# A change to a kernel

A Trainium2 kernel in raw Bass. Each change is traced through the code before it is run; then its result is given, and at the end why.

## The inputs

From the reference program:

~~~python
D_MODEL = 1024
BATCH = 1
SEQ = 256
DEPTH = 1
CONV_CH = 512
CONV_WIDTH = 31
N_HEADS = 8
HEAD_DIM = 64
ATTN_W = N_HEADS * HEAD_DIM
MOBA_BLOCK = 256
MOBA_TOPK = 3
Q_CHUNK = 128
N_EXPERTS = 32
TOP_K = 4
D_FF = D_MODEL
SWIGLU_LIMIT = 7.0
SWIGLU_ALPHA = 1.702
MOE_ROWS = 256
N_IN = 2 * CONV_CH + 3 * ATTN_W + 2 * D_MODEL
EPS = 1e-6
kernel_name = "hybrid_conformer_moba_moe_block"
_drawn_inputs = setup_inputs
def setup_inputs(seed: int = 0) -> dict:
    key = jax.random.key(seed)
    ks = jax.random.split(key, 20)
    L, D, C, A, E, F = DEPTH, D_MODEL, CONV_CH, ATTN_W, N_EXPERTS, D_FF
    n = jax.random.normal
    f32 = jnp.float32
    return {
        "x": n(ks[0], (BATCH, SEQ, D), f32),
        "norm1_g": 1.0 + 0.01 * n(ks[1], (L, D), f32),
        "w_in": n(ks[2], (L, D, N_IN), f32) * D ** -0.5,
        "b_gates": 0.01 * n(ks[3], (L, 2 * D), f32),
        "conv_dw": n(ks[4], (L, CONV_WIDTH, C), f32) * CONV_WIDTH ** -0.5,
        "conv_dw_b": 0.01 * n(ks[5], (L, C), f32),
        "conv_ln_g": 1.0 + 0.01 * n(ks[6], (L, C), f32),
        "conv_ln_b": 0.01 * n(ks[7], (L, C), f32),
        "w_conv_out": n(ks[8], (L, C, D), f32) * C ** -0.5,
        "q_norm_g": 1.0 + 0.01 * n(ks[9], (L, HEAD_DIM), f32),
        "k_norm_g": 1.0 + 0.01 * n(ks[10], (L, HEAD_DIM), f32),
        "w_attn_out": n(ks[11], (L, A, D), f32) * A ** -0.5,
        "w_out": n(ks[12], (L, D, D), f32) * D ** -0.5,
        "norm2_g": 1.0 + 0.01 * n(ks[13], (L, D), f32),
        "w_router": n(ks[14], (L, D, E), f32) * D ** -0.5,
        "b_router": 0.01 * n(ks[15], (L, E), f32),
        "w_up_gate": n(ks[16], (L, E, D, 2 * F), f32) * D ** -0.5,
        "b_up_gate": 0.01 * n(ks[17], (L, E, 2 * F), f32),
        "w_down": n(ks[18], (L, E, F, D), f32) * F ** -0.5,
        "b_down": 0.01 * n(ks[19], (L, E, D), f32),
    }
def setup_inputs(seed=0):
    import zlib
    import numpy as np
    out = dict(_drawn_inputs(seed))
    spreads = {}
    factors = {'norm1_g': 2.987,
     'b_gates': 8.0,
     'conv_dw_b': 8.72,
     'conv_ln_g': 68.217,
     'conv_ln_b': 76.35,
     'q_norm_g': 22.674,
     'k_norm_g': 8.0,
     'b_router': 10.332,
     'b_up_gate': 25.768,
     'b_down': 95.153,
     'norm2_g': 12.052}
    for name, (base, spread) in spreads.items():
        noise = np.random.default_rng([zlib.crc32(name.encode()), seed]).standard_normal(out[name].shape)
        drawn = base * np.exp(spread * noise) if base else spread * noise
        out[name] = __import__('jax').numpy.asarray(drawn.astype(out[name].dtype))
    for name, factor in factors.items():
        out[name] = (out[name] * factor).astype(out[name].dtype)
    return out
~~~

## The kernel

This version passes the check below. Parts that the changes do not touch are left out, as marked.

~~~python
import concourse.bass as bass
from concourse import mybir
from contextlib import ExitStack
F32 = mybir.dt.float32
F32R = mybir.dt.float32r
I32 = mybir.dt.int32
U32 = mybir.dt.uint32
ALU = mybir.AluOpType
ACT = mybir.ActivationFunctionType
AX = mybir.AxisListType
P = 128
T = 256
MT = T // P
D = 1024
KD = D // P
CC = 512
KC = CC // P
TAPS = 31
HEADS = 8
HD = 64
E = 32
TOPK = 4
FF = 1024
LIMIT = 7.0
ALPHA = 1.702
EPS = 1e-6
SLOTS = 64
MAX_TILES = T // SLOTS
ITEMS = TOPK * T // SLOTS + E + 1
T_FIRST, T_EXPERT, T_TILE, T_ORDER = 0, E + 1, E + 1 + ITEMS, E + 1 + 2 * ITEMS
TABLE = T_ORDER + E
WIDE_FIRST, WIDE_EVERY = 3, 4
GROUPS = 9
FAR = 1e30
def hybrid_block(nc, x, norm1_g, w_in, b_gates, conv_dw, conv_dw_b, conv_ln_g, conv_ln_b, w_conv_out,
# ... lines 36 to 38 left out
    with ctx:
        def sb(name, shape, dt=F32):
            return ctx.enter_context(nc.sbuf_tensor(name, shape, dt))
        def sem(name):
            return ctx.enter_context(nc.semaphore(name))
        def sb_placed(name, columns):
            t = sb(name, [P, columns])
            return t, nc.sbuf_base - 4 * columns
        UP_EVEN, EVEN_AT = sb_placed("up_even", KD * 2 * FF)
        UP_ODD, ODD_AT = sb_placed("up_odd", KD * 2 * FF)
        DOWN, DOWN_AT = sb_placed("down", KD * D)
        up = [r[:, :].rearrange("p (k n) -> p k n", k=KD) for r in (UP_EVEN, UP_ODD)]
        down = DOWN[:, :].rearrange("p (k n) -> p k n", k=KD)
        REG_H = sb("reg_h", [P, 2048])
        REG_U = sb("reg_u", [P, 2048])
        REG_E, E_AT = sb_placed("reg_e", 4096)
        REG_R = sb("reg_r", [P, 1152])
        slots = [REG_E[:, :], DOWN[:, 0:4096], DOWN[:, 4096:8192]]
        def part(name, at, column, n):
            return nc.alloc_sbuf_tensor_at(name, [P, n], F32R, offset=at + 4 * column)
        w_lo = [part("w_lo0", E_AT, 0, 4096), part("w_lo1", DOWN_AT, 0, 4096), part("w_lo2", DOWN_AT, 4096, 4096)]
        w_hi = [part("w_hi0", EVEN_AT, 0, 4096), part("w_hi1", EVEN_AT, 4096, 4096)]
        u_r = [part(n, EVEN_AT, 8192 + 2048 * i, 2048)[:, :].rearrange("p (k t) -> p k t", k=KD)
               for i, n in enumerate(("u_hi", "u_lo"))]
        ao_r = [part(n, ODD_AT, 10240 + 1024 * i, 1024)[:, :].rearrange("p (k t) -> p k t", k=KC)
# ... lines 64 to 66 left out
        def tmp(at, n, **kw):
            v = UP_ODD[:, at:at + n]
            return v.rearrange("p (a b) -> p a b", **kw) if kw else v
        gates = tmp(0, 4096, a=16)
        junk = tmp(2048, 1024)
# ... lines 72 to 83 left out
        kT = tmp(14336, 1024, a=KC)
        pT = [tmp(15360 + 384 * i, 384, a=3) for i in range(2)]
        prod = sq[:, 0:2, :]
        hx = REG_H[:, :].rearrange("p (m d) -> p m d", m=MT)
        uT = REG_U[:, :].rearrange("p (k t) -> p k t", k=KD)
        mixT = uT
        u2T = uT
        u2 = REG_E[:, 0:2048].rearrange("p (m d) -> p m d", m=MT)
        bup = REG_E[:, 2048:3072]
        rows = REG_R[0:46, 512:640]
        dwr = REG_R[0:TAPS, 0:512]
        sc = [REG_R[:, 384 * i:384 * i + 384] for i in range(3)]
        junk2 = REG_R[:, 0:1024]
        eq = REG_R[:, 512:768].rearrange("p (m j e) -> p m j e", m=MT, j=TOPK)
        eqg = REG_R[:, 768:1024].rearrange("p (m j e) -> p m j e", m=MT, j=TOPK)
        trow = REG_R[0:1, 640:640 + ITEMS]
        past = REG_R[0:E, 1024:1024 + ITEMS]
        ACT_A, ACT_B, ACT_C, YR = [REG_H[:, 512 * i:512 * i + 512] for i in range(4)]
        actT = REG_U[:, 0:512].rearrange("p (i s) -> p i s", i=4)
        XT = REG_R[:, 0:512].rearrange("p (k s) -> p k s", k=KD)
        hot = REG_R[:, 512:640].rearrange("p (m s) -> p m s", m=MT)
        hotg = REG_R[:, 640:896].rearrange("p (m s) -> p m s", m=MT)
        outs = UP_EVEN[:, 0:2048].rearrange("p (m d) -> p m d", m=MT)
        bdown = sb("bdown", [E, D])
        gT = sb("gates_t", [E, T])
        wr = sb("wr", [P, KD, E])
        ident = sb("ident", [P, P])
        tri = sb("tri", [P, P])
        ones = sb("ones", [P, P])
        iota = sb("iota", [P, T])
        par = sb("par", [P, 46])
        dwT = sb("dwT", [P, KC, TAPS])
# ... lines 116 to 128 left out
        gt4 = sb("gt4", [P, MT, TOPK])
        gate = sb("gate", [P, MT, E])
        msk = sb("msk", [P, MT, E])
        pos = sb("pos", [P, MT, E])
        tcol = sb("tcol", [E, 3])
        wide = sb("wide", [E, 1])
        key = sb("key", [E, 4])
        turn = sb("turn", [E, 1])
        before = sb("before", [E, E])
# ... lines 138 to 142 left out
        pick = sb("pick", [P, E])
        half_of = sb("half_of", [P, P])
        gcur = sb("gcur", [P, MT])
        gslot = sb("gslot", [P, 1])
        bias_r = sb("bias_r", [P, 2, 512], F32R)
        sel = sb("sel", [P, P], F32R)
# ... lines 149 to 153 left out
        bank = [ctx.enter_context(nc.psum_tensor(f"bank{i}", [P, 512], F32)) for i in range(8)]
        HG, HL, GA, YB = bank[0:4]
        S_BANKS, T_BANK, O_BANK = bank[4:6], bank[6], bank[7]
        PAR_BANK, RSTD_BANK = bank[4:6]
# ... lines 158 to 171 left out
        pool_const, qk_scaled, p_scaled = sem("pool_const"), sem("qk_scaled"), sem("p_scaled")
        act_step, dve_step, pool_step = sem("act_step"), sem("dve_step"), sem("pool_step")
# ... lines 174 to 182 left out
        ss2, std2, u2_ready, u2T_ready, v0_ready, expg, tab_ready, gTf, gT_ready, cum_ready = [
            sem(n) for n in ("ss2", "std2", "u2_ready", "u2T_ready", "v0_ready", "expg", "tab_ready", "gTf", "gT_ready", "cum_ready")]
# ... lines 185 to 188 left out
        hot_ready, gathered, xt_ready, hotT_full, scattered, hotT_ready = [
            sem(n) for n in ("hot_ready", "gathered", "xt_ready", "hotT_full", "scattered", "hotT_ready")]
# ... lines 191 to 197 left out
        win = w_in.rearrange("(k p) n -> p k n", p=P)
        stream = [(win[:, :, 512 * i:512 * i + 512], slots[i % 3].rearrange("p (k n) -> p k n", k=KD))
                  for i in range(GROUPS)]
        ATT_W, CONV_W, OUT_W = GROUPS, GROUPS + 1, GROUPS + 2
# ... lines 202 to 206 left out
        for half in range(2):
            stream.append((wout[:, :, 512 * half:512 * half + 512],
                           slots[(OUT_W + half) % 3].rearrange("p (k n) -> p k n", k=KD)))
        def w_parts(i):
            k = stream[i][1].shape[1]
            return [t[:, :].rearrange("p (k n) -> p k n", k=k) for t in (w_hi[i % 2], w_lo[i % 3])]
        def half_cols(w, b):
            n = w.shape[2] // 2
            return w[:, :, b * n:(b + 1) * n]
        def arrived(eng, i):
            eng.wait_ge(slot_in[i % 3], 16 * (i // 3 + (1 if i % 3 else 0)))
        U_XT = 0
        U_G = U_XT + 4
        def group_use(i, b):
            b += 2 * i
            return U_G + b + (b > 15) + (b > 16)
        U_MEAN, U_VAR = U_G + 16, U_G + 18
        U_ATT = U_G + 2 * GROUPS + 2
        U_CONV = U_ATT + 4
        U_OUT = U_CONV + 4
        U_U2T = U_OUT + 4
        U_LOG = U_U2T + 4
        U_TAB = U_LOG + 1
        U_GT = U_TAB + 1
        U_WIDE = U_GT + 1
        U_KEYS = U_WIDE + 1
        U_TURN = U_KEYS + 1
        U_ENDS = U_TURN + 1
        U_ITEMS = U_ENDS + 1
        SCORES = 2
        EXPS = SCORES + 1
        LAST_USE = [group_use(i, 1) for i in range(GROUPS)] + [U_ATT + 3, U_CONV + 3, U_OUT + 1, U_OUT + 3]
        def full(eng, u):
            eng.wait_ge(bank_full[u % 4], u // 4 + 1)
        def freed(eng, u):
            eng.wait_ge(bank_free[u % 4], u // 4 + 1)
        def used(eng, i):
            full(eng, LAST_USE[i])
        @block.sync
        def _(sp):
            for m in range(MT):
                sp.dma_start(hx[:, m, :], x[m * P:(m + 1) * P, :]).then_inc(x_in[m], 16)
            sp.dma_start(dwr, conv_dw).then_inc(par_in, 16)
            sp.dma_start(rows[16:32, :], b_gates.rearrange("(r c) -> r c", c=P)).then_inc(par_in, 16)
            for r, src in ((44, q_norm_g), (45, k_norm_g)):
                sp.dma_start(rows[r:r + 1, :].rearrange("r (h d) -> r h d", h=2),
                             src.rearrange("(r h d) -> r h d", r=1, h=1).to_broadcast([1, 2, HD])).then_inc(par_in, 16)
            def load_up(par_, c, e):
                sp.dma_start(up[par_][:, c, :], w_up_gate[e, c * P:(c + 1) * P, :]).then_inc(up_in[par_][c], 16)
            def load_down(c, e):
                sp.dma_start(down[:, 2 * c:2 * c + 2, :],
                             w_down[e, 2 * c * P:(2 * c + 2) * P, :].rearrange("(r p) n -> p r n", p=P)
                             ).then_inc(down_in[c], 16)
# ... lines 260 to 290 left out
            load_up(1, 4, 1)
            sp.wait_ge(cum_ready, 1)
            with sp.Fori(1, E // 2 - 1) as pair:
                for a in range(2):
# ... lines 295 to 311 left out
            def last_up(t, need):
                for c in range(KD):
                    sp.wait_ge(up_done[c], need)
                    sp.dma_start(up[t % 2][:, c, :],
                                 w_up_gate[bass.ds(expert[t], 1), c * P:(c + 1) * P, :].rearrange("e p n -> p (e n)")
                                 ).then_inc(up_in[t % 2][c], 16)
            def last_down(t, need):
                for c in range(4):
                    sp.wait_ge(down_done[c], need)
                    sp.dma_start(down[:, 2 * c:2 * c + 2, :],
                                 w_down[bass.ds(expert[t], 1), 2 * c * P:(2 * c + 2) * P, :].rearrange(
                                     "e (r p) n -> p (e r) n", p=P)).then_inc(down_in[c], 16)
# ... lines 324 to 334 left out
        def _(pool):
# ... lines 336 to 338 left out
            nc.gpsimd.affine_select(out=ident[:], in_=ones[:], compare_op=ALU.is_equal, fill=0.0,
                                    base=0, pattern=[[-1, P]], channel_multiplier=1).then_inc(pool_const, 1)
            nc.gpsimd.affine_select(out=tri[:], in_=ones[:], compare_op=ALU.is_gt, fill=0.0,
                                    base=0, pattern=[[1, P]], channel_multiplier=-1).then_inc(pool_const, 1)
            nc.gpsimd.iota(iota[:], [[1, T]], base=0, channel_multiplier=0,
                           allow_small_or_imprecise_dtypes=True).then_inc(pool_const, 1)
            nc.gpsimd.iota(dist[:, 0:P], [[-1, P]], base=0, channel_multiplier=1,
                           allow_small_or_imprecise_dtypes=True).then_inc(pool_step, 1)
# ... lines 347 to 349 left out
            nc.gpsimd.affine_select(out=dist[:, 0:P], in_=dist[:, 0:P], compare_op=ALU.is_ge, fill=FAR,
                                    base=0, pattern=[[-1, P]], channel_multiplier=1).then_inc(pool_const, 1)
            nc.gpsimd.affine_select(out=dist[:, P:3 * P], in_=dist[:, P:3 * P], compare_op=ALU.is_ge, fill=FAR,
                                    base=P, pattern=[[-1, T]], channel_multiplier=1).then_inc(pool_const, 1)
            nc.gpsimd.memset(hp, 0.0).then_inc(pool_const, 1)
            nc.gpsimd.iota(exp_col[:, 1:2], [[0, 1]], base=0, channel_multiplier=1,
                           allow_small_or_imprecise_dtypes=True).then_inc(expert_const, 1)
            nc.gpsimd.iota(exp_col[:, 2:3], [[0, 1]], base=0, channel_multiplier=-1,
                           allow_small_or_imprecise_dtypes=True).then_inc(expert_const, 1)
            pool.wait_ge(expert_const, 2)
            nc.gpsimd.tensor_scalar(later[:], exp_col[:, 1:2], 2.0, None, ALU.is_ge).then_inc(expert_const, 1)
            nc.gpsimd.memset(half_of[:], 0.0).then_inc(pool_step, 1)
            pool.wait_ge(pool_step, 5)
            for q in range(4):
                pool.wait_ge(pool_const, 6 + 2 * q)
                nc.gpsimd.tensor_copy(pick[q * E:(q + 1) * E, :], ident[0:E, 0:E]).then_inc(pool_const, 1)
                c = (q % 2) * SLOTS
                pool.wait_ge(pool_const, 7 + 2 * q)
                nc.gpsimd.memset(half_of[q * E:(q + 1) * E, c:c + SLOTS], 1.0).then_inc(pool_const, 1)
            pool.wait_ge(pool_const, 14)
            for i in range(1, len(stream)):
                hi, lo = w_parts(i)
# ... lines 372 to 378 left out
            pool.wait_ge(bias_hi, 1)
            nc.gpsimd.tensor_tensor(bias_r[SLOTS:P], b2[SLOTS:P], bias_r[SLOTS:P].bitcast(F32), ALU.subtract).then_inc(bias_ready, 1)
        @block.scalar
        def _(act):
            steps = [0]
            def step(ins):
                steps[0] += 1
                ins.then_inc(act_step, 1)
                act.wait_ge(act_step, steps[0])
            for r, src, n in ((0, norm1_g, 8), (8, norm2_g, 8), (32, conv_dw_b, 4), (36, conv_ln_g, 4), (40, conv_ln_b, 4)):
                act.dma_start(rows[r:r + n, :], src.rearrange("(r c) -> r c", c=P)).then_inc(par_in, 16)
            act.wait_ge(pool_const, 1)
            step(nc.scalar.activation(st[:, 2:3], epst[:], ACT.Sqrt))
            for m in range(MT):
# ... lines 393 to 401 left out
            def weights_high(i, b):
                arrived(act, i)
                nc.scalar.activation(half_cols(w_parts(i)[0], b), half_cols(stream[i][1], b), ACT.Identity).then_inc(w_hi_ready, 1)
# ... lines 405 to 437 left out
            def gate_bank(b, func):
                u = group_use(5, b)
                full(act, u)
                for c in range(2):
                    k = 2 * b + c
                    ins = nc.scalar.activation(gates[:, k, :], bank[u % 4][:, c * T:(c + 1) * T], func, bias=bgc[:, k:k + 1])
                ins.then_inc(bank_free[u % 4], 1)
# ... lines 445 to 502 left out
            for m in range(MT):
                nc.scalar.activation(u2[:, m, :], hx[:, m, :], ACT.Identity, scale=st[:, 6 + m:7 + m]).then_inc(u2_ready, 1)
            act.wait_ge(v0_ready, 1)
            for m in range(MT):
                ins = nc.scalar.activation(gt4[:, m, :], top[:, m, 0:TOPK], ACT.Exp, bias=st[:, 16 + m:17 + m],
                                           accum_out=st[:, 18 + m:19 + m])
            ins.then_inc(expg, 1)
            act.wait_ge(cum_ready, 1)
            items = act.value_load(cum[0:1, E:E + 1], min_val=1, max_val=ITEMS - 1)
            with act.Fori(0, items) as n:
# ... lines 513 to 528 left out
        def _(dve):
            steps = [0]
            def done(ins):
                steps[0] += 1
                ins.then_inc(dve_step, 1)
                return steps[0]
            def step(ins):
                dve.wait_ge(dve_step, done(ins))
            nc.vector.memset(ys[:].bitcast(F32), 0.0).then_inc(y_ready, 1)
            nc.vector.memset(hotT[:].bitcast(F32), 0.0).then_inc(hotT_ready, 1)
# ... lines 539 to 556 left out
            nc.vector.tensor_tensor(u_r[1], uT, u_r[0].bitcast(F32), ALU.subtract).then_inc(u_lo_ready, 1)
            dve.wait_ge(pool_const, 6)
            for b in range(2):
                for u in (U_G + b, U_G + 2 + b):
# ... lines 561 to 588 left out
            for j in range(4):
                i, m = divmod(j, 2)
                dve.wait_ge(qkT_full, j + 1)
                nc.vector.tensor_scalar((qT, kT)[i][:, :, m * P:(m + 1) * P], bank[4 + j][:].rearrange("p (a b) -> p a b", a=4),
                                        (qg, kg)[i], None, ALU.mult).then_inc(qkT_ready, 1)
            def attention_low(c):
                dve.wait_ge(o_hi, c + 1)
                nc.vector.tensor_tensor(ao_r[1][:, c, :], O_BANK[:, 0:T], ao_r[0][:, c, :].bitcast(F32), ALU.subtract).then_inc(o_read, 1)
            for h in range(HEADS + 1):
                if h < HEADS:
# ... lines 599 to 603 left out
                    nc.vector.scalar_tensor_tensor(s, dist, -slope * HD ** 0.5, S_BANKS[h % 2][:, 0:384],
                                                   ALU.mult, ALU.add).then_inc(s_read, 1)
                    dve.wait_ge(s_read, h + 1)
                    done(nc.vector.reduce_max(mx[:, h % 2, 0:1], s[:, 0:P], AX.X))
                    step(nc.vector.reduce_max(mx[:, h % 2, 1:2], s[:, P:3 * P], AX.X))
                    nc.vector.tensor_scalar(nmx[:, h % 2, :], mx[:, h % 2, :], -HD ** -0.5, None, ALU.mult).then_inc(nmx_ready, 1)
                if h >= 1:
                    g = h - 1
# ... lines 612 to 614 left out
                    s = sc[g % 3]
                    nc.vector.tensor_scalar(s[:, 0:P], s[:, 0:P], rsm[:, g % 2, 0:1], None, ALU.mult).then_inc(p_scaled, 1)
                    nc.vector.tensor_scalar(s[:, P:3 * P], s[:, P:3 * P], rsm[:, g % 2, 1:2], None, ALU.mult).then_inc(p_scaled, 1)
                if h < HEADS:
                    taps(*[early_taps + (TAPS - early_taps) * (h + i) // HEADS for i in range(2)])
# ... lines 620 to 623 left out
            nc.vector.scalar_tensor_tensor(xc, bank[U_MEAN % 4][:, 0:T].unsqueeze(1).to_broadcast([P, KC, T]), -1.0 / CC, cv,
                                           ALU.mult, ALU.add).then_inc(bank_free[U_MEAN % 4], 1)
            freed(dve, U_MEAN)
            nc.vector.tensor_tensor(sq, xc, xc, ALU.mult).then_inc(sqr_ready, 1)
# ... lines 628 to 646 left out
            def mix_low(b):
                dve.wait_ge(mix_hi, b + 1)
                m = slice(2 * b, 2 * b + 2)
                nc.vector.tensor_tensor(u_r[1][:, m, :], mixT[:, m, :], u_r[0][:, m, :].bitcast(F32), ALU.subtract).then_inc(mix_lo, 1)
            for b in range(4):
# ... lines 652 to 655 left out
                nc.vector.tensor_tensor(prod, bank[u % 4][:].rearrange("p (a b) -> p a b", a=2),
                                        gates[:, 2 * b:2 * b + 2, :], ALU.mult).then_inc(bank_free[u % 4], 1)
                freed(dve, u)
                freed(dve, U_ATT + b)
                nc.vector.tensor_tensor(mixT[:, 2 * b:2 * b + 2, :], mixT[:, 2 * b:2 * b + 2, :], prod, ALU.add).then_inc(mix_ready, 1)
                if b >= 1:
                    mix_low(b - 1)
            mix_low(3)
            def add_to_h(n, m):
                u = U_OUT + 2 * n + m
                full(dve, u)
                hs = hx[:, m, n * 512:(n + 1) * 512]
                nc.vector.tensor_tensor(hs, hs, bank[u % 4][:], ALU.add).then_inc(bank_free[u % 4], 1)
            for m in range(MT):
                add_to_h(0, m)
            for m in range(MT):
                add_to_h(1, m)
                for b in range(2):
                    u = U_U2T + 2 * m + b
                    full(dve, u)
                    nc.vector.tensor_tensor(u2T[:, 4 * b:4 * b + 4, m * P:(m + 1) * P],
                                            bank[u % 4][:].rearrange("p (a b) -> p a b", a=4),
                                            g2c[:, 4 * b:4 * b + 4].unsqueeze(2).to_broadcast([P, 4, P]),
                                            ALU.mult).then_inc(bank_free[u % 4], 1)
            dve.wait_ge(std2, 1)
            nc.vector.reciprocal(st[:, 6:8], st[:, 14:16]).then_inc(rstd2, 1)
            dve.wait_ge(rstd2, 1)
            full(dve, U_LOG)
            dve.wait_ge(small_in, 48)
            for m in range(MT):
                ins = nc.vector.scalar_tensor_tensor(lg[:, m, :], bank[U_LOG % 4][:, m * E:(m + 1) * E], st[:, 6 + m:7 + m],
                                                     brt[:], ALU.mult, ALU.add)
            ins.then_inc(bank_free[U_LOG % 4], 1)
            freed(dve, U_LOG)
            for m in range(MT):
                last = done(nc.vector.max(top[:, m, :], lg[:, m, :]))
            dve.wait_ge(dve_step, last)
            nc.vector.tensor_scalar(st[:, 16:18], top[:, :, 0], -1.0, None, ALU.mult).then_inc(v0_ready, 1)
            for m in range(MT):
                last = done(nc.vector.max_index(topi[:, m, :], top[:, m, :], lg[:, m, :]))
            dve.wait_ge(dve_step, last)
            step(nc.vector.tensor_copy(topf[:], topi[:]))
            full_shape = [P, MT, TOPK, E]
            step(nc.vector.tensor_tensor(eq, iota[:, 0:E].unsqueeze(1).unsqueeze(1).to_broadcast(full_shape),
                                         topf[:, :, 0:TOPK].unsqueeze(3).to_broadcast(full_shape), ALU.is_equal))
            nc.vector.tensor_reduce(msk[:], eq.rearrange("p m j e -> p m e j"), AX.X, ALU.add).then_inc(tab_ready, 1)
            dve.wait_ge(expg, 1)
            step(nc.vector.reciprocal(st[:, 18:20], st[:, 18:20]))
            step(nc.vector.tensor_tensor(gt4[:], gt4[:], st[:, 18:20].unsqueeze(2).to_broadcast([P, MT, TOPK]), ALU.mult))
            step(nc.vector.tensor_tensor(eqg, eq, gt4[:].unsqueeze(3).to_broadcast(full_shape), ALU.mult))
            nc.vector.tensor_reduce(gate[:], eqg.rearrange("p m j e -> p m e j"), AX.X, ALU.add).then_inc(gTf, 1)
            full(dve, U_TAB)
            tb = bank[U_TAB % 4]
            cn = tb[0:E, 2 * E:2 * E + 1]
            step(nc.vector.tensor_scalar(tcol[:, 0:1], cn, float(SLOTS), 1.0, ALU.is_gt, ALU.add))
            dve.wait_ge(expert_const, 3)
            nc.vector.tensor_scalar(wide[:], cn, float(SLOTS), later[:], ALU.is_gt, ALU.mult).then_inc(wide_ready, 1)
            step(nc.vector.scalar_tensor_tensor(tcol[:, 1:2], cn, 2.0 * SLOTS, tcol[:, 0:1], ALU.is_gt, ALU.add))
            step(nc.vector.scalar_tensor_tensor(exp_col[:, 0:1], cn, 3.0 * SLOTS, tcol[:, 1:2], ALU.is_gt, ALU.add))
            dve.wait_ge(tab_ready, 1)
            nc.vector.scalar_tensor_tensor(pos[:], tb[:, 0:2 * E].rearrange("p (m e) -> p m e", m=MT), 1.0, msk[:],
                                           ALU.add, ALU.mult).then_inc(bank_free[U_TAB % 4], 1)
            full(dve, U_WIDE)
            w = bank[U_WIDE % 4][0:E, 0:1]
            step(nc.vector.scalar_tensor_tensor(key[:, 0:1], exp_col[:, 1:2], -2.0, w, ALU.add, ALU.subtract))
            step(nc.vector.tensor_scalar(key[:, 1:2], w, float(WIDE_EVERY), WIDE_FIRST + 0.5, ALU.mult, ALU.add))
            step(nc.vector.tensor_scalar(key[:, 2:3], key[:, 1:2], key[:, 0:1], wide[:], ALU.subtract, ALU.mult))
            nc.vector.tensor_tensor(key[:, 3:4], key[:, 2:3], key[:, 0:1], ALU.add).then_inc(bank_free[U_WIDE % 4], 1)
            full(dve, U_GT)
            nc.vector.tensor_copy(gT[:], bank[U_GT % 4][0:E, 0:T]).then_inc(bank_free[U_GT % 4], 1)
            freed(dve, U_WIDE)
            full(dve, U_KEYS)
            step(nc.vector.tensor_scalar(before[:], bank[U_KEYS % 4][0:E, 0:E], key[:, 3:4], None, ALU.is_lt))
            step(nc.vector.tensor_reduce(turn[:], before[:], AX.X, ALU.add))
            nc.vector.tensor_scalar(at_turn[:], iota[0:E, 0:E + 1], turn[:], None, ALU.is_equal).then_inc(bank_free[U_KEYS % 4], 1)
            full(dve, U_TURN)
            nc.vector.tensor_copy(by_turn[:], bank[U_TURN % 4][0:E, 0:2]).then_inc(bank_free[U_TURN % 4], 1)
            full(dve, U_ENDS)
            nc.vector.tensor_scalar(past, iota[0:E, 0:ITEMS], bank[U_ENDS % 4][0:E, 0:1], None, ALU.is_ge).then_inc(bank_free[U_ENDS % 4], 1)
            freed(dve, U_TAB)
            done(nc.vector.tensor_scalar(pos[:], pos[:], -1.0, None, ALU.add))
            full(dve, U_ITEMS)
            ib = bank[U_ITEMS % 4]
            done(nc.vector.tensor_copy(cum[0:1, T_FIRST:T_FIRST + E + 1], ib[0:1, 0:E + 1]))
            done(nc.vector.tensor_copy(cum[0:1, T_EXPERT:T_EXPERT + ITEMS], ib[0:1, 64:64 + ITEMS]))
            done(nc.vector.tensor_copy(cum[0:1, T_ORDER:T_ORDER + E], ib[0:1, 192:192 + E]))
            step(nc.vector.tensor_tensor(trow, iota[0:1, 0:ITEMS], ib[0:1, 128:128 + ITEMS], ALU.subtract))
            nc.vector.tensor_scalar(cum[0:1, T_TILE:T_TILE + ITEMS], trow, MAX_TILES - 1.0, None, ALU.min).then_inc(cum_ready, 1)
            dve.wait_ge(cum_ready, 1)
            dve.wait_ge(pool_const, 14)
            def build(n):
                e = dve.value_load(cum[0:1, bass.ds(n + T_EXPERT, 1)], min_val=0, max_val=E - 1)
                j = dve.value_load(cum[0:1, bass.ds(n + T_TILE, 1)], min_val=0, max_val=MAX_TILES - 1)
                slot = iota[:, bass.ds(j * SLOTS, SLOTS)]
                for m in range(MT):
                    nc.vector.tensor_scalar(hot[:, m, :], slot, pos[:, m, bass.ds(e, 1)], None, ALU.is_equal).then_inc(hot_ready, 1)
                for m in range(MT):
                    place = pos[:, m, bass.ds(e, 1)]
                    nc.vector.tensor_scalar(hotg[:, m, :].rearrange("p (r s) -> p r s", r=2),
                                            slot.unsqueeze(1).to_broadcast([P, 2, SLOTS]),
                                            place, None, ALU.is_equal).then_inc(hot_ready, 1)
                    nc.vector.tensor_scalar(gcur[:, m:m + 1], gate[:, m, bass.ds(e, 1)], 1.0, None, ALU.mult).then_inc(hot_ready, 1)
                nc.vector.tensor_scalar(sel[:], half_of[:], pick[:, bass.ds(e, 1)], None, ALU.mult).then_inc(hot_ready, 1)
            def gathered_to_xt(n):
                dve.wait_ge(gathered, n + 1)
                nc.vector.tensor_tensor(XT, GA[:].rearrange("p (k s) -> p k s", k=KD),
                                        g2c.unsqueeze(2).to_broadcast([P, KD, SLOTS]), ALU.mult).then_inc(xt_ready, 1)
            build(0)
            dve.wait_ge(seeded, 1)
            nc.vector.memset(ACT_C[:, 0:1], 0.0).then_inc(h_free, 1)
            gathered_to_xt(0)
            items = dve.value_load(cum[0:1, E:E + 1], min_val=1, max_val=ITEMS - 1)
            with dve.Fori(0, items) as n:
                dve.wait_ge(scattered, n + 1)
                nc.vector.tensor_copy(hotT[:], GA[:, 0:T].rearrange("p (m t) -> p m t", m=MT)).then_inc(moe_step, 1)
                nc.vector.tensor_copy(gslot[:], GA[:, T:T + 1]).then_inc(hotT_ready, 1)
                build(n + 1)
                dve.wait_ge(up_done[KD - 1], n + 1)
                nc.vector.tensor_scalar(ACT_A, HG[:], LIMIT, None, ALU.min).then_inc(clip_ready, 1)
                nc.vector.tensor_scalar(ACT_C, HL[:], LIMIT, -LIMIT, ALU.min, ALU.max).then_inc(h_free, 1)
                dve.wait_ge(clip_ready, n + 1)
                dve.wait_ge(h_free, n + 2)
                nc.vector.scalar_tensor_tensor(ACT_C, ACT_C, 1.0, ACT_A, ALU.add, ALU.mult).then_inc(moe_step, 1)
                dve.wait_ge(moe_step, 2 * n + 2)
                dve.wait_ge(sigm_ready, n + 1)
# ... lines 781 to 784 left out
                for half in range(2):
                    r = slice(half * SLOTS, (half + 1) * SLOTS)
                    ins = nc.vector.tensor_tensor(ys[SLOTS:P, half, :], YR[r, :], ys[0:SLOTS, half, :].bitcast(F32), ALU.subtract)
                ins.then_inc(y_ready, 1)
            dve.wait_ge(scattered, items + 1)
# ... lines 790 to 792 left out
        def _(pe):
            mm = nc.tensor.matmul
            def claim(u):
                if u >= 4:
                    freed(pe, u - 4)
            def product(o, lhs, rhs, n):
                for k in range(n):
                    ins = mm(o, lhs(k), rhs(k), start=(k == 0), stop=(k == n - 1))
                return ins
            pe.wait_ge(pool_const, 1)
            for m in range(MT):
                pe.wait_ge(x_in[m], 16)
# ... lines 805 to 818 left out
            ins.then_inc(rstd_row, 1)
            def product3(o, lhs, rhs, n, before=None):
                for k in range(n):
                    if before:
                        before(k)
                    for i, (a, b) in enumerate(((0, 0), (0, 1), (1, 0))):
                        ins = mm(o, lhs(a, k), rhs(b, k), start=(k == 0 and i == 0), stop=(k == n - 1 and i == 2))
                return ins
            def split(i, b):
                pe.wait_ge(w_lo_ready, 2 * (i - 1) + b + 1)
            def channel_group_bank(i, b, after=None):
                split(i, b)
                w = w_parts(i)
# ... lines 832 to 854 left out
            for b in range(2):
                channel_group_bank(1, b)
            def token_group(i, base, before=None):
                w = w_parts(i)
                for b in range(2):
                    split(i, b)
                    for m in range(MT):
                        u = base + m
                        if b == 0:
                            claim(u)
                        ins = product3(bank[u % 4][:, b * T:(b + 1) * T], lambda a, k: u_r[a][:, k, m * P:(m + 1) * P],
                                       lambda a, k: w[a][:, k, b * T:(b + 1) * T], KD, before if b == 0 and m == 0 else None)
                        if b == 1:
                            ins.then_inc(bank_full[u % 4], 1)
            for i in range(2, 5):
                token_group(i, U_G + 2 * i)
            def head(h):
                q0 = (h % 2) * HD
                return slice(q0, q0 + HD), h // 2
            def scores(h):
                r, c = head(h)
                if h < 2:
                    pe.wait_ge(qkT_ready, 4)
                else:
                    pe.wait_ge(s_read, h - 1)
                s = S_BANKS[h % 2]
                mm(s[:, 0:P], qT[r, c, 0:P], kT[r, c, 0:P], start=True, stop=True)
                mm(s[:, P:3 * P], qT[r, c, P:T], kT[r, c, :], start=True, stop=True).then_inc(s_full, 1)
            def transposed_probs(h):
                pe.wait_ge(p_scaled, 2 * h + 2)
                if h >= 1:
                    pe.wait_ge(t_read, h)
                for j in range(3):
                    ins = nc.tensor.transpose(T_BANK[:, j * P:(j + 1) * P], sc[h % 3][:, j * P:(j + 1) * P], ident[:])
                ins.then_inc(t_full, 1)
            def attend(h):
                r, c = head(h)
                pe.wait_ge(t_read, h + 1)
                if h % 2 == 0 and h >= 2:
                    pe.wait_ge(o_read, h // 2)
                p = pT[h % 2]
                v = [vv[:, m, h * HD:(h + 1) * HD] for m in range(MT)]
                mm(O_BANK[r, 0:P], v[0], p[:, 0, :], start=True, stop=True)
                mm(O_BANK[r, P:T], v[0], p[:, 1, :], start=True, stop=False)
                mm(O_BANK[r, P:T], v[1], p[:, 2, :], start=False, stop=True).then_inc(pv_done, 1)
            def qk_transposes():
                pe.wait_ge(qk_scaled, 2)
                for j in range(4):
                    i, m = divmod(j, 2)
                    for c in range(KC):
                        ins = nc.tensor.transpose(bank[4 + j][:, c * P:(c + 1) * P], (qn, kn)[i][:, m, c * P:(c + 1) * P], ident[:])
                    ins.then_inc(qkT_full, 1)
# ... lines 907 to 931 left out
            def branch(i, base, src, b):
                if b % 2 == 0:
                    split(i, b // 2)
                w = w_parts(i)
                u = base + b
                claim(u)
                for c in range(2):
                    ch = 2 * b + c
                    ins = product3(bank[u % 4][:, c * T:(c + 1) * T], lambda a, k: w[a][:, k, ch * P:(ch + 1) * P],
                                   lambda a, k: src[a][:, k, :], KC)
                ins.then_inc(bank_full[u % 4], 1)
# ... lines 943 to 949 left out
            def transpose_h(m):
                freed(pe, U_OUT + m)
                freed(pe, U_OUT + 2 + m)
                for b in range(2):
                    u = U_U2T + 2 * m + b
                    claim(u)
                    for j in range(4):
                        k = 4 * b + j
                        ins = nc.tensor.transpose(bank[u % 4][:, j * P:(j + 1) * P], hx[:, m, k * P:(k + 1) * P], ident[:])
                    ins.then_inc(bank_full[u % 4], 1)
            def logits(m):
                for b in range(2):
                    freed(pe, U_U2T + 2 * m + b)
                return product(bank[U_LOG % 4][:, m * E:(m + 1) * E], lambda k: u2T[:, k, m * P:(m + 1) * P], lambda k: wr[:, k, :], KD)
            w = w_parts(OUT_W + 1)
            for b in range(2):
                split(OUT_W + 1, b)
            for m in range(MT):
                u = U_OUT + 2 + m
                claim(u)
                for b in range(2):
                    ins = product3(bank[u % 4][:, b * T:(b + 1) * T], lambda a, k: u_r[a][:, k, m * P:(m + 1) * P],
                                   lambda a, k: w[a][:, k, b * T:(b + 1) * T], KD)
                    if b == 1:
                        ins.then_inc(bank_full[u % 4], 1)
                    elif m == 1:
                        transpose_h(0)
            pe.wait_ge(small_in, 48)
            claim(U_LOG)
            logits(0)
            transpose_h(1)
            def seed(j):
                return mm(acc[j][:], ident[:], hx[:, j // 2, j % 2 * 512:(j % 2 + 1) * 512], start=True, stop=False, skip_group_check=True)
            seed(0)
            logits(1).then_inc(bank_full[U_LOG % 4], 1)
            seed(1)
            seed(2)
            pe.wait_ge(tab_ready, 1)
            claim(U_TAB)
            tb = bank[U_TAB % 4]
            mm(tb[:, 0:E], tri[:], msk[:, 0, :], start=True, stop=True)
            mm(tb[:, E:2 * E], ones[:], msk[:, 0, :], start=True, stop=False)
            mm(tb[:, E:2 * E], tri[:], msk[:, 1, :], start=False, stop=True)
            mm(tb[0:E, 2 * E:2 * E + 1], msk[:, 0, :], ones[:, 0:1], start=True, stop=False)
            mm(tb[0:E, 2 * E:2 * E + 1], msk[:, 1, :], ones[:, 0:1], start=False, stop=True).then_inc(bank_full[U_TAB % 4], 1)
            pe.wait_ge(wide_ready, 1)
            claim(U_WIDE)
            mm(bank[U_WIDE % 4][0:E, 0:1], tri[0:E, 0:E], wide[:], start=True, stop=True).then_inc(bank_full[U_WIDE % 4], 1)
            pe.wait_ge(gTf, 1)
            claim(U_GT)
            for m in range(MT):
                ins = mm(bank[U_GT % 4][0:E, m * P:(m + 1) * P], gate[:, m, :], ident[:], start=True, stop=True)
            ins.then_inc(bank_full[U_GT % 4], 1)
            freed(pe, U_WIDE)
            claim(U_KEYS)
            mm(bank[U_KEYS % 4][0:E, 0:E], key[:, 3:4].to_broadcast([E, E]), ident[0:E, 0:E], start=True, stop=True).then_inc(bank_full[U_KEYS % 4], 1)
            freed(pe, U_KEYS)
            claim(U_TURN)
            o = bank[U_TURN % 4]
            mm(o[0:E, 0:1], at_turn[:, 0:E], exp_col[:, 0:1], start=True, stop=True)
            mm(o[0:E, 1:2], at_turn[:, 0:E], exp_col[:, 2:3], start=True, stop=False)
            mm(o[0:E, 1:2], at_turn[:, 1:E + 1], exp_col[:, 1:2], start=False, stop=True).then_inc(bank_full[U_TURN % 4], 1)
            freed(pe, U_TURN)
            claim(U_ENDS)
            tiles, jump = by_turn[:, 0:1], by_turn[:, 1:2]
            mm(bank[U_ENDS % 4][0:E, 0:1], tri[0:E, 0:E], tiles, start=True, stop=False)
            mm(bank[U_ENDS % 4][0:E, 0:1], ident[0:E, 0:E], tiles, start=False, stop=True).then_inc(bank_full[U_ENDS % 4], 1)
            claim(U_ITEMS)
            ib = bank[U_ITEMS % 4]
            mm(ib[0:1, 0:E + 1], tiles, tri[0:E, 0:E + 1], start=True, stop=True)
            mm(ib[0:1, 192:192 + E], exp_col[:, 1:2], at_turn[:, 0:E], start=True, stop=True)
            freed(pe, U_ENDS)
            mm(ib[0:1, 64:64 + ITEMS], jump, past, start=True, stop=True)
            mm(ib[0:1, 128:128 + ITEMS], tiles, past, start=True, stop=True).then_inc(bank_full[U_ITEMS % 4], 1)
            def scatter():
                for m in range(MT):
                    for half in range(2):
                        ins = mm(acc[2 * m + half][:], hotT[:, m, :], ys[:, half, :], start=False, stop=False, skip_group_check=True)
                ins.then_inc(scattered, 1)
            def gather(n):
                pe.wait_ge(hot_ready, 7 * n + MT)
                for k in range(KD):
                    for m in range(MT):
                        ins = mm(GA[:, k * SLOTS:(k + 1) * SLOTS], u2[:, m, k * P:(k + 1) * P], hot[:, m, :],
                                 start=(m == 0), stop=(m == MT - 1))
                ins.then_inc(gathered, 1)
            seed(3).then_inc(seeded, 1)
            pe.wait_ge(u2_ready, MT)
            gather(0)
            pe.wait_ge(bias_ready, 1)
            pe.wait_ge(cum_ready, 1)
            places = [(b_[half * SLOTS:(half + 1) * SLOTS, :], (2 * g + half) * 512)
                      for g, b_ in enumerate((HG, HL)) for half in range(2)]
            with pe.Fori(0, E // 2) as pair:
                for a in range(2):
                    e = pe.snap(2 * pair + a)
                    first = pe.value_load(cum[0:1, bass.ds(e, 1)], min_val=0, max_val=ITEMS - 1)
                    end = pe.value_load(cum[0:1, bass.ds(e + 1, 1)], min_val=1, max_val=ITEMS - 1)
                    with pe.Fori(first, end) as n:
                        pe.wait_ge(xt_ready, n + 1)
                        for m in range(MT):
                            nc.tensor.transpose(GA[:, m * P:(m + 1) * P], hotg[:, m, :], ident[:])
                        mm(GA[:, T:T + 1], hotg[:, 0, :], gcur[:, 0:1], start=True, stop=False)
                        mm(GA[:, T:T + 1], hotg[:, 1, :], gcur[:, 1:2], start=False, stop=True)
                        pe.wait_ge(h_free, n + 1)
                        for g, b_ in enumerate((HG, HL)):
                            mm(b_[:], sel[:], bias_r[:, g, :], start=True, stop=False, skip_group_check=True)
                        for k in range(KD):
                            pe.wait_ge(up_in[a][k], 16 * pair + 16)
                            for o, f in places:
                                ins = mm(o, XT[:, k, :], up[a][:, k, f:f + 512], start=False, stop=(k == KD - 1), skip_group_check=True)
                            ins.then_inc(up_done[k], 1)
                            if k == 1:
                                pe.wait_ge(y_ready, n + 1)
                                pe.wait_ge(hotT_ready, n + 1)
                                scatter()
                        gather(n + 1)
                        pe.wait_ge(act_ready, n + 1)
                        for i in range(4):
# ... lines 1069 to 1086 left out
_INS = ["x", "norm1_g", "w_in", "b_gates", "conv_dw", "conv_dw_b", "conv_ln_g", "conv_ln_b", "w_conv_out",
        "q_norm_g", "k_norm_g", "w_attn_out", "w_out", "norm2_g", "w_router", "b_router",
        "w_up_gate", "b_up_gate", "w_down", "b_down"]
def kernel(**inputs):
# ... lines 1091 to 1095 left out
    for name in _INS:
# ... lines 1097 to 1099 left out
        args.append(nc.dram_tensor("in_" + name, a.shape, mybir.dt.from_np(a.dtype), kind="ExternalInput").ap())
    result = nc.dram_tensor("out_0", (T, D), F32, kind="ExternalOutput").ap()
# ... lines 1102 to 1105 left out
~~~

## The check

Each version is built for the chip and then run in the instruction-level simulator with its race detector on. The run must end, and the outputs must be finite and agree with the reference within bounds. A version can fail by a data race, a semaphore race, a deadlock, NaN or inf, wrong values, a read of memory that it has not written, or a refusal by the build. The simulator fills memory that was never written with NaN and refuses most reads of bytes that still belong to an earlier tile.

## Change 1, to the kernel above

~~~diff
--- before.py
+++ after.py
@@ -227,12 +227,12 @@
         U_U2T = U_OUT + 4
         U_LOG = U_U2T + 4
         U_TAB = U_LOG + 1
-        U_GT = U_TAB + 1
-        U_WIDE = U_GT + 1
-        U_KEYS = U_WIDE + 1
-        U_TURN = U_KEYS + 1
-        U_ENDS = U_TURN + 1
-        U_ITEMS = U_ENDS + 1
+        U_WIDE = U_TAB + 2
+        U_GT = U_TAB + 3
+        U_KEYS = U_TAB + 4
+        U_TURN = U_TAB + 6
+        U_ENDS = U_TAB + 7
+        U_ITEMS = U_TAB + 8
         SCORES = 2
         EXPS = SCORES + 1
         LAST_USE = [group_use(i, 1) for i in range(GROUPS)] + [U_ATT + 3, U_CONV + 3, U_OUT + 1, U_OUT + 3]
@@ -680,6 +680,16 @@
             dve.wait_ge(std2, 1)
             nc.vector.reciprocal(st[:, 6:8], st[:, 14:16]).then_inc(rstd2, 1)
             dve.wait_ge(rstd2, 1)
+            def build_hot(slot, e):
+                for m in range(MT):
+                    nc.vector.tensor_scalar(hot[:, m, :], slot, pos[:, m, e], None, ALU.is_equal).then_inc(hot_ready, 1)
+            def build_rest(slot, e):
+                for m in range(MT):
+                    nc.vector.tensor_scalar(hotg[:, m, :].rearrange("p (r s) -> p r s", r=2),
+                                            slot.unsqueeze(1).to_broadcast([P, 2, SLOTS]),
+                                            pos[:, m, e], None, ALU.is_equal).then_inc(hot_ready, 1)
+                    nc.vector.tensor_scalar(gcur[:, m:m + 1], gate[:, m, e], 1.0, None, ALU.mult).then_inc(hot_ready, 1)
+                nc.vector.tensor_scalar(sel[:], half_of[:], pick[:, e], None, ALU.mult).then_inc(hot_ready, 1)
             full(dve, U_LOG)
             dve.wait_ge(small_in, 48)
             for m in range(MT):
@@ -715,6 +725,8 @@
             dve.wait_ge(tab_ready, 1)
             nc.vector.scalar_tensor_tensor(pos[:], tb[:, 0:2 * E].rearrange("p (m e) -> p m e", m=MT), 1.0, msk[:],
                                            ALU.add, ALU.mult).then_inc(bank_free[U_TAB % 4], 1)
+            freed(dve, U_TAB)
+            step(nc.vector.tensor_scalar(pos[:], pos[:], -1.0, None, ALU.add))
             full(dve, U_WIDE)
             w = bank[U_WIDE % 4][0:E, 0:1]
             step(nc.vector.scalar_tensor_tensor(key[:, 0:1], exp_col[:, 1:2], -2.0, w, ALU.add, ALU.subtract))
@@ -723,6 +735,7 @@
             nc.vector.tensor_tensor(key[:, 3:4], key[:, 2:3], key[:, 0:1], ALU.add).then_inc(bank_free[U_WIDE % 4], 1)
             full(dve, U_GT)
             nc.vector.tensor_copy(gT[:], bank[U_GT % 4][0:E, 0:T]).then_inc(bank_free[U_GT % 4], 1)
+            build_hot(iota[:, 0:SLOTS], slice(0, 1))
             freed(dve, U_WIDE)
             full(dve, U_KEYS)
             step(nc.vector.tensor_scalar(before[:], bank[U_KEYS % 4][0:E, 0:E], key[:, 3:4], None, ALU.is_lt))
@@ -732,8 +745,8 @@
             nc.vector.tensor_copy(by_turn[:], bank[U_TURN % 4][0:E, 0:2]).then_inc(bank_free[U_TURN % 4], 1)
             full(dve, U_ENDS)
             nc.vector.tensor_scalar(past, iota[0:E, 0:ITEMS], bank[U_ENDS % 4][0:E, 0:1], None, ALU.is_ge).then_inc(bank_free[U_ENDS % 4], 1)
-            freed(dve, U_TAB)
-            done(nc.vector.tensor_scalar(pos[:], pos[:], -1.0, None, ALU.add))
+            dve.wait_ge(pool_const, 14)
+            build_rest(iota[:, 0:SLOTS], slice(0, 1))
             full(dve, U_ITEMS)
             ib = bank[U_ITEMS % 4]
             done(nc.vector.tensor_copy(cum[0:1, T_FIRST:T_FIRST + E + 1], ib[0:1, 0:E + 1]))
@@ -741,26 +754,17 @@
             done(nc.vector.tensor_copy(cum[0:1, T_ORDER:T_ORDER + E], ib[0:1, 192:192 + E]))
             step(nc.vector.tensor_tensor(trow, iota[0:1, 0:ITEMS], ib[0:1, 128:128 + ITEMS], ALU.subtract))
             nc.vector.tensor_scalar(cum[0:1, T_TILE:T_TILE + ITEMS], trow, MAX_TILES - 1.0, None, ALU.min).then_inc(cum_ready, 1)
-            dve.wait_ge(cum_ready, 1)
-            dve.wait_ge(pool_const, 14)
             def build(n):
                 e = dve.value_load(cum[0:1, bass.ds(n + T_EXPERT, 1)], min_val=0, max_val=E - 1)
                 j = dve.value_load(cum[0:1, bass.ds(n + T_TILE, 1)], min_val=0, max_val=MAX_TILES - 1)
                 slot = iota[:, bass.ds(j * SLOTS, SLOTS)]
-                for m in range(MT):
-                    nc.vector.tensor_scalar(hot[:, m, :], slot, pos[:, m, bass.ds(e, 1)], None, ALU.is_equal).then_inc(hot_ready, 1)
-                for m in range(MT):
-                    place = pos[:, m, bass.ds(e, 1)]
-                    nc.vector.tensor_scalar(hotg[:, m, :].rearrange("p (r s) -> p r s", r=2),
-                                            slot.unsqueeze(1).to_broadcast([P, 2, SLOTS]),
-                                            place, None, ALU.is_equal).then_inc(hot_ready, 1)
-                    nc.vector.tensor_scalar(gcur[:, m:m + 1], gate[:, m, bass.ds(e, 1)], 1.0, None, ALU.mult).then_inc(hot_ready, 1)
-                nc.vector.tensor_scalar(sel[:], half_of[:], pick[:, bass.ds(e, 1)], None, ALU.mult).then_inc(hot_ready, 1)
+                build_hot(slot, bass.ds(e, 1))
+                build_rest(slot, bass.ds(e, 1))
             def gathered_to_xt(n):
                 dve.wait_ge(gathered, n + 1)
                 nc.vector.tensor_tensor(XT, GA[:].rearrange("p (k s) -> p k s", k=KD),
                                         g2c.unsqueeze(2).to_broadcast([P, KD, SLOTS]), ALU.mult).then_inc(xt_ready, 1)
-            build(0)
+            dve.wait_ge(cum_ready, 1)
             dve.wait_ge(seeded, 1)
             nc.vector.memset(ACT_C[:, 0:1], 0.0).then_inc(h_free, 1)
             gathered_to_xt(0)
@@ -984,6 +988,16 @@
             logits(1).then_inc(bank_full[U_LOG % 4], 1)
             seed(1)
             seed(2)
+            def gather_part(k):
+                for m in range(MT):
+                    ins = mm(GA[:, k * SLOTS:(k + 1) * SLOTS], u2[:, m, k * P:(k + 1) * P], hot[:, m, :],
+                             start=(m == 0), stop=(m == MT - 1))
+                return ins
+            def gather(n):
+                pe.wait_ge(hot_ready, 7 * n + MT)
+                for k in range(KD):
+                    ins = gather_part(k)
+                ins.then_inc(gathered, 1)
             pe.wait_ge(tab_ready, 1)
             claim(U_TAB)
             tb = bank[U_TAB % 4]
@@ -1003,12 +1017,18 @@
             freed(pe, U_WIDE)
             claim(U_KEYS)
             mm(bank[U_KEYS % 4][0:E, 0:E], key[:, 3:4].to_broadcast([E, E]), ident[0:E, 0:E], start=True, stop=True).then_inc(bank_full[U_KEYS % 4], 1)
+            pe.wait_ge(hot_ready, MT)
+            pe.wait_ge(u2_ready, MT)
+            freed(pe, U_U2T + 1)
+            for k in range(3):
+                gather_part(k)
             freed(pe, U_KEYS)
             claim(U_TURN)
             o = bank[U_TURN % 4]
             mm(o[0:E, 0:1], at_turn[:, 0:E], exp_col[:, 0:1], start=True, stop=True)
             mm(o[0:E, 1:2], at_turn[:, 0:E], exp_col[:, 2:3], start=True, stop=False)
             mm(o[0:E, 1:2], at_turn[:, 1:E + 1], exp_col[:, 1:2], start=False, stop=True).then_inc(bank_full[U_TURN % 4], 1)
+            gather_part(3)
             freed(pe, U_TURN)
             claim(U_ENDS)
             tiles, jump = by_turn[:, 0:1], by_turn[:, 1:2]
@@ -1018,6 +1038,7 @@
             ib = bank[U_ITEMS % 4]
             mm(ib[0:1, 0:E + 1], tiles, tri[0:E, 0:E + 1], start=True, stop=True)
             mm(ib[0:1, 192:192 + E], exp_col[:, 1:2], at_turn[:, 0:E], start=True, stop=True)
+            gather_part(4)
             freed(pe, U_ENDS)
             mm(ib[0:1, 64:64 + ITEMS], jump, past, start=True, stop=True)
             mm(ib[0:1, 128:128 + ITEMS], tiles, past, start=True, stop=True).then_inc(bank_full[U_ITEMS % 4], 1)
@@ -1026,16 +1047,10 @@
                     for half in range(2):
                         ins = mm(acc[2 * m + half][:], hotT[:, m, :], ys[:, half, :], start=False, stop=False, skip_group_check=True)
                 ins.then_inc(scattered, 1)
-            def gather(n):
-                pe.wait_ge(hot_ready, 7 * n + MT)
-                for k in range(KD):
-                    for m in range(MT):
-                        ins = mm(GA[:, k * SLOTS:(k + 1) * SLOTS], u2[:, m, k * P:(k + 1) * P], hot[:, m, :],
-                                 start=(m == 0), stop=(m == MT - 1))
-                ins.then_inc(gathered, 1)
+            for k in range(5, KD):
+                ins = gather_part(k)
+            ins.then_inc(gathered, 1)
             seed(3).then_inc(seeded, 1)
-            pe.wait_ge(u2_ready, MT)
-            gather(0)
             pe.wait_ge(bias_ready, 1)
             pe.wait_ge(cum_ready, 1)
             places = [(b_[half * SLOTS:(half + 1) * SLOTS, :], (2 * g + half) * 512)
~~~

### Trace

1. The hunks in order.
- Use numbers are renumbered, altering the banks of GT, KEYS, TURN, ENDS and ITEMS.
- `build_hot` and `build_rest` are defined (`hot`, `hotg`, `gcur`, `sel`, `hot_ready`).
- The `pos` minus 1 moves up, with `freed(dve, U_TAB)`, and becomes a `step`.
- `build_hot(iota[:, 0:SLOTS], slice(0, 1))` goes after the GT copy.
- `build_rest` with the same arguments goes after `past`, with the `pool_const` 14 wait. The old `pos` lines leave.
- `build(n)` calls the two helpers. `build(0)` leaves, and the `cum_ready` wait moves below the definitions.
- PE gets `gather_part` and an earlier `gather`.
- Parts 0-2 of GA go after KEYS, part 3 after TURN, part 4 inside ITEMS, and parts 5-7 with the `gathered` increment before `seed(3)`. `gather(0)` and its late `u2_ready` wait leave.

2. Use numbers. U_G=4, U_ATT=4+18+2=24, U_CONV=28, U_OUT=32, U_U2T=36, U_LOG=40, U_TAB=41. New: WIDE=43 (bank 3), GT=44 (bank 0), KEYS=45 (bank 1), TURN=47 (bank 3), ENDS=48 (bank 0), ITEMS=49 (bank 1). Uses 42 and 46, both bank 2, are skipped. Does a skipped use break the counting of `u // 4 + 1`? Bank 0 needs 11, 12, 13 for 40, 44, 48. Bank 1 needs 11, 12, 13 for 41, 45, 49. Bank 3 needs 10, 11, 12 for 39, 43, 47. Each use increments once, so every value is reached; bank 2 ends at 10 with use 38 and nobody waits for more.

3. Claims. WIDE waits for 39, GT for 40, KEYS for 41, TURN for 43, ENDS for 44, ITEMS for 45. All are freed by DVE ops that stand before the data PE then needs. GT is now numbered after WIDE, and PE issues WIDE first in both versions. No cycle there.

4. Is GA (bank 2) free when parts 0-2 are written? The new line is `freed(pe, U_U2T + 1)`, which is use 37, bank 1, not bank 2. The last bank 2 use is 38, read by DVE into `u2T`. Earlier on the same queue `logits(1)` runs `freed(pe, U_U2T + 2 * m + b)` with m=1, b=0, which is use 38. That wait closes the bank 2 read; the new one adds nothing.

5. Does the early gather deadlock? PE issues KEYS, then waits for `hot_ready` 2. DVE reaches `build_hot` after WIDE and `full(dve, U_GT)`, both issued by PE before KEYS. ACT increments `u2_ready` before its `v0_ready` wait. All of it can progress.

6. Operands of the early gather. `hot` is columns 512:640 of REG_R, over `eq` (512:768). The reads of `eq` are the `msk` reduction (DVE waited `tab_ready`) and the `eqg` product (stepped). `pos` minus 1 is stepped before `build_hot`, after `freed(dve, U_TAB)` had ordered the previous `pos` write. `u2` is covered by `pe.wait_ge(u2_ready, MT)`. GA groups run one after another, each started and finished before the next, in disjoint 64-column ranges; a later start clears bits of finished groups only, as the Trainium skill's PSUM page says that bits, not data, are cleared.

7. Is item 0 always expert 0, tile 0? `later` is e >= 2, so `wide` is 0 for experts 0 and 1. Their `key[:, 3:4]` is -2 and -1. Other narrow experts hold e-2-w, at least 0 since w counts earlier wide experts from 2 on; wide ones hold at least 3.5. Expert 0 has turn 0, with at least one tile because of the `ALU.add` of 1.0. The constants `iota[:, 0:SLOTS]` and `slice(0, 1)` are right.

8. Counts of `hot_ready`. `build_hot` gives 2, `build_rest` gives 2+2+1=5, total 7. `gather(1)` waits for 9, as before; at n=2 it waits for 16.

9. `build_rest` inputs. `gate` is reduced with `gTf`; PE waits for it, and `full(dve, U_GT)` brings the order back to DVE. That also orders the read of `eqg` (768:1024) before `hotg` (640:896) is written. `pick` and `half_of` have the `pool_const` 14 wait in front.

10. Who writes the bytes of `hotg` between `build_rest` and PE's read? `hotg = REG_R[:, 640:896]`. `trow = REG_R[0:1, 640:640 + ITEMS]`, with ITEMS = 1024/64+32+1 = 49, so partition 0, columns 640:689. The DVE order is now: `past`, `build_rest`, `full(dve, U_ITEMS)`, three copies into `cum`, then `step(nc.vector.tensor_tensor(trow, iota[0:1, 0:ITEMS], ib[0:1, 128:128 + ITEMS], ALU.subtract))`. So `trow` lands on `hotg[0, 0, 0:49]` after it was built. Before the change `build(0)` came after `cum_ready`, when `trow` was dead. `hot` at 512:640 and `past` at 1024:1073 are clear of it. Nothing rebuilds `hotg` before item 0: `build(n + 1)` at n=0 makes item 1 and waits for `scattered` first.

11. What does PE read? At item 0, `nc.tensor.transpose(GA[:, m * P:(m + 1) * P], hotg[:, m, :], ident[:])` with m=0 puts token 0's row into column 0 of `hotT`. Rows 0..48 there now hold `trow`, that is n minus the first item of the current expert: the unclamped tile index of item n, and past the last item n minus the total, growing. If token 0 is routed to expert 0, its place is slot 0 and should be 1; `trow[0]` is 0, so the high half of its contribution is lost. Otherwise the row should be all zero, yet it holds 1, 2 or 3 at every item that is a second or later tile. `scatter()` then adds the high half of the `ys` rows of other tokens' slots to token 0. `gslot` is spoilt too, by `mm(GA[:, T:T + 1], hotg[:, 0, :], gcur[:, 0:1], ...)`, whenever gate[0, 0] is non-zero.

12. Is the damage visible? It needs an expert with more than 64 tokens placed early, or token 0 on expert 0. With `conv_ln_g` times 68 the activations after the norm have a large mean common to all tokens if the left-out activation is one-sided, so expert loads are uneven. The code schedules wide experts from turn 3 on, so an early item such as 4 to 6 would be a second tile. Token 0's row is then off by whole expert outputs of another token. The values stay finite.

13. Is it also a race? Both writes are VectorE's, with several VectorE ops and a wait between, and the skill's page on TensorE calls VectorE's queue strict FIFO. PE reads `hotg` after `xt_ready`, which DVE raises after both writes, and the `trow` write is stepped. A report for an unwaited write after write is possible, less likely than the wrong value.

14. Remaining places. HG and HL for item 0: `h_free` follows the `cum_ready` wait, so the ITEMS reads of bank 1 are done; ENDS is covered by `freed(pe, U_ENDS)`, and bank 3 by `freed(pe, U_TURN)`. The `value_load` calls come after `dve.wait_ge(cum_ready, 1)`.

15. Weighing. Banks, counts and waits hold; the overwrite of `hotg[0, 0, 0:49]` by `trow` happens on every schedule. The forecast is wrong values in the row of token 0, with a write-after-write report as the lesser possibility.

Verdict before the run: it gives wrong values (chance of passing: 8 in 100).

### Result

The version failed with a data race.

~~~text
RaceCondition: Single-core race (core 0)
WRITE(reg_r) without proper synchronization with prior op WRITE(reg_r) which is DVE instruction #276, but this WRITE is only synchronized with DVE instructions through #275.
Prior Instruction I-1516 : DVE TensorScalarPtr wait:S[pool_const]>=14 out=[dt.float32@reg_r_set+640:[[1152, 128], [1, 128]]] in=[dt.float32@iota_set:[[256, 128], [0, 2], [1, 64]], dt.float32@pos_set:[[64, 128], [1, 1]]] op0=AluOpType.is_equal reverse0=False op1=AluOpType.bypass reverse1=False apply_transpose=False is_tensor_scalar_addr=False is_scalar_tensor_tensor=False is_tensor_tensor_scan=False negate_second_output=False  update:S[hot_ready]++1
Current Instruction I-1525 : DVE TensorTensor out=[dt.float32@reg_r_set+640:[[1152, 1], [1, 49]]] in=[dt.float32@iota_set:[[256, 1], [1, 49]], dt.float32@bank1_set+128:[[512, 1], [1, 49]]] op=AluOpType.subtract  update:S[dve_step]++1
~~~

## Trying a fix

Step 10 found this overwrite. I-1516 is `build_rest`'s m=0 write of `hotg` at `reg_r_set+640`; I-1525 is `trow`'s 49 columns there, synchronized only through DVE #275, not #276. A wait would legalise the clobber; `trow` needs its own columns, and those behind `past` are printed-free.

~~~diff
--- before.py
+++ after.py
@@ -97,5 +97,5 @@
         eq = REG_R[:, 512:768].rearrange("p (m j e) -> p m j e", m=MT, j=TOPK)
         eqg = REG_R[:, 768:1024].rearrange("p (m j e) -> p m j e", m=MT, j=TOPK)
-        trow = REG_R[0:1, 640:640 + ITEMS]
+        trow = REG_R[0:1, 1024 + ITEMS:1024 + 2 * ITEMS]
         past = REG_R[0:E, 1024:1024 + ITEMS]
         ACT_A, ACT_B, ACT_C, YR = [REG_H[:, 512 * i:512 * i + 512] for i in range(4)]
~~~

`trow` moves to columns 1073:1122, inside the 1152 of REG_R, behind `past` at 1024:1073 and clear of `hot` and `hotg`, which end at 896. The older owner there is `sc[2]`, whose last head is long finished. No semaphore count changes. The remaining risks are a left-out user of those columns and a second fault hidden by the first; the early gather's banks, operands and counts appear sound, so a pass is likely. Chance of passing: 91 in 100.

The patched version passed the check.

The run confirms that giving `trow` its own columns removes the fault; on a chip the patched version was not run. It cures the overwrite, adds no wait and gives up no part of the change. "printed-free" is false: `sc[2]` covers 768:1152, but its last use, head 5, is long over. Computing the difference in the `T_TILE` part of `cum` and clamping it there would be another place, not tested.

## Why change 1 failed

The deciding rule comes from the message: a VectorE write over an earlier VectorE write needs a wait or an explicit drain that covers the earlier one. Before the change, `build(0)` stood after `step(...trow...)` and `dve.wait_ge(cum_ready, 1)`, so `trow` was complete and dead. A chip would be harmed too (not run): with the writes landing in program order, `trow` destroys part of `hotg` before PE transposes it.

The trace in hindsight. Step 10 found the overlap, and step 13 ranked its outcome wrongly. Step 13 said "Both writes are VectorE's, with several VectorE ops and a wait between" and leaned on strict FIFO, without checking what that wait covers. `full(dve, U_ITEMS)` reaches back only to `past`, through `freed(pe, U_ENDS)`; `build_rest` follows `past` and increments only `hot_ready`, on which DVE does not wait. Step 13 also called the `trow` write "stepped", but that orders what comes later, not the earlier `hotg` write. The kernel's own `step` around dependent VectorE ops, and the Trainium skill's VectorE page, which refuses to let the DRAIN stand in for a semaphore on a same-engine read after write, pointed to a checker that demands the wait. The race detector speaks at the write, before any output is compared.

Step 12 says the damage needs an expert with more than 64 tokens placed early or token 0 on expert 0. That is too narrow: step 11 itself notes the growing values past the last item. Step 12 also misplaces the wide experts. The first has key 3.5, behind the keys -2, -1, 0, 1, 2 and 3, so it has turn 6, not 3, and its second tile is item 7 at the earliest. An earlier second tile can come only from expert 0 or 1, which `later` keeps out of `wide`. Step 15's "Banks, counts and waits hold" is false for the waits, since none covers `build_rest` before the `trow` write. The wrong values of steps 11 and 12 were not seen in any run.

To carry over. When a block that fills a scratch region is moved ahead of another use of an overlapping alias, compare the column ranges, then list which semaphore wait proves the first write complete. A PE round trip covers the VectorE instructions only up to the last one that PE had waited for. If the first write is still needed, a wait for that write is not enough: the second use needs other columns, or must be written and read before the first write, or be written after the last read of the first.
